# A change to a kernel

A Trainium2 kernel in raw Bass. Each change is traced through the code before it is run; then its result is given, and at the end why.

## The inputs

From the reference program:

~~~python
D_MODEL = 1024
BATCH = 1
SEQ = 128
DEPTH = 1
DEC_BATCH = 1
DEC_SEQ = 1024
PAST_LEN = 256
GRID_W = 64
HEAD_DIM = 64
N_HEADS = D_MODEL // HEAD_DIM
N_KV_HEADS = N_HEADS // 4
KV_GROUP = N_HEADS // N_KV_HEADS
ROPE_THETA = 10000.0
Q_BLOCK = 128
R_DK = 128
R_HEADS = D_MODEL // R_DK
R_DV = D_MODEL // R_HEADS
CHUNK = 64
D_FF = 2816
EPS = 1e-6
ATT_W = N_HEADS * HEAD_DIM
KV_W = N_KV_HEADS * HEAD_DIM
REC_K = R_HEADS * R_DK
REC_V = R_HEADS * R_DV
IN_WIDTHS = (ATT_W, KV_W, KV_W, REC_K, REC_K, REC_K, REC_V, REC_V, D_MODEL, D_MODEL)
IN_W = sum(IN_WIDTHS)
IN_SPLITS = tuple(int(s) for s in np.cumsum(IN_WIDTHS)[:-1])
kernel_name = "hybrid_gqa_hgrn2_diffusion_step"
_drawn_inputs = setup_inputs
def setup_inputs(seed: int = 0) -> dict:
    key = jax.random.key(seed)
    ks = jax.random.split(key, 24)
    d = D_MODEL
    def nrm(k, shape, s):
        return jax.random.normal(k, shape, jnp.float32) * s
    return {
        "x_prompt": nrm(ks[0], (BATCH, SEQ, d), 1.0),
        "x_sample": nrm(ks[1], (DEC_BATCH, DEC_SEQ, d), 1.0),
        "c": nrm(ks[2], (DEC_BATCH, d), 1.0),
        "cache_k": nrm(ks[3], (DEC_BATCH, DEPTH, PAST_LEN, N_KV_HEADS, HEAD_DIM), 1.0),
        "cache_v": nrm(ks[4], (DEC_BATCH, DEPTH, PAST_LEN, N_KV_HEADS, HEAD_DIM), 1.0),
        "state_hgrn": nrm(ks[5], (DEC_BATCH, DEPTH, 2, R_HEADS, R_DK, R_DV), 0.5),
        "c_ctx": nrm(ks[6], (d,), 1.0),
        "ada_w": nrm(ks[7], (DEPTH, d, 6 * d), 0.5 * d ** -0.5),
        "ada_b": nrm(ks[8], (DEPTH, 6 * d), 0.02),
        "norm1": 1.0 + nrm(ks[9], (DEPTH, d), 0.02),
        "norm2": 1.0 + nrm(ks[10], (DEPTH, d), 0.02),
        "w_in": nrm(ks[11], (DEPTH, d, IN_W), d ** -0.5),
        "q_norm": 1.0 + nrm(ks[12], (DEPTH, HEAD_DIM), 0.02),
        "k_norm": 1.0 + nrm(ks[13], (DEPTH, HEAD_DIM), 0.02),
        "hgrn_lb_logits": nrm(ks[14], (2, DEPTH + 1, REC_K), 0.1),
        "hgrn_norm": 1.0 + nrm(ks[15], (DEPTH, R_DV), 0.02),
        "w_o": nrm(ks[16], (DEPTH, d, d), d ** -0.5),
        "w_up": nrm(ks[17], (DEPTH, d, 2 * D_FF), d ** -0.5),
        "conv_w": nrm(ks[18], (DEPTH, 3, 2 * D_FF), 3 ** -0.5),
        "conv_b": nrm(ks[19], (DEPTH, 2 * D_FF), 0.02),
        "w_down": nrm(ks[20], (DEPTH, D_FF, d), D_FF ** -0.5),
        "final_norm": 1.0 + nrm(ks[21], (d,), 0.02),
    }
def setup_inputs(seed=0):
    import zlib
    import numpy as np
    out = dict(_drawn_inputs(seed))
    spreads = {}
    factors = {'cache_k': 8.0,
     'cache_v': 8.0,
     'state_hgrn': 8.0,
     'norm1': 2.889,
     'norm2': 8.0,
     'q_norm': 8.0,
     'k_norm': 7.841,
     'hgrn_norm': 8.0,
     'conv_b': 8.0,
     'final_norm': 7.484}
    for name, (base, spread) in spreads.items():
        noise = np.random.default_rng([zlib.crc32(name.encode()), seed]).standard_normal(out[name].shape)
        drawn = base * np.exp(spread * noise) if base else spread * noise
        out[name] = __import__('jax').numpy.asarray(drawn.astype(out[name].dtype))
    for name, factor in factors.items():
        out[name] = (out[name] * factor).astype(out[name].dtype)
    return out
~~~

## The kernel

This version passes the check below. Parts that the changes do not touch are left out, as marked.

~~~python
from contextlib import ExitStack
import concourse.bass as bass
from concourse import mybir
F32 = mybir.dt.float32
F32R = mybir.dt.float32r
BF16 = mybir.dt.bfloat16
ALU = mybir.AluOpType
ACT = mybir.ActivationFunctionType
LN_EXP = "natural_log_exp_and_others"
AX_X = mybir.AxisListType.X
P = 128
D = 1024
KC = D // P
T_CTX, T_LAT = 128, 1024
T = T_CTX + T_LAT
# ... lines 16 to 18 left out
HEAD = 64
NKV, GQ = 4, 4
PAST = 256
NKC = NT + PAST // P
CH = 64
# ... lines 24 to 33 left out
        self.eng, self.sem, self.base, self.n = eng, sem, base, 0
# ... lines 35 to 46 left out
def build(nc, a, outs):
    y_prompt, y_sample, out_k, out_v, out_state = outs
    rec_dram = nc.dram_tensor("rec_scratch", (RH, P, T), F32, kind="Internal").ap()
    mix_dram = nc.dram_tensor("mix_scratch", (KC, P, T), F32, kind="Internal").ap()
# ... lines 51 to 64 left out
        def sem(name):
            sems.append(nc.alloc_semaphore(name))
            return sems[-1]
# ... lines 68 to 339 left out
def phase1(nc, a, sem, W, w_in64, HH, HL, ident, ones, lb, lb1, lb1n, rgain, w_in, rec_dram, out_state, spent, MOD, A2, C2, SEL):
    with ExitStack() as ctx:
# ... lines 342 to 399 left out
        with nc.Block() as block:
# ... lines 401 to 728 left out
            def _(dve):
# ... lines 730 to 747 left out
                def gates(h, behind_mod=False):
# ... lines 749 to 774 left out
                def chain_states(r):
# ... lines 776 to 778 left out
                    for j in range(NT):
                        dve.wait_ge(kv_done, r * NT + j + 1)
                        for d, order in enumerate((FWD, BWD)):
# ... lines 782 to 786 left out
                            nc.vector.scalar_tensor_tensor(S[:, d, nxt, :], S[:, d, c, :], EL[:, d, c:c + 1], kvps[:, j % 2, d * P:(d + 1) * P],
                                                           ALU.mult, ALU.add).then_inc(st[d], 1)
                            count[d] += 1
                        assert count == [links(0, j), links(1, j)]
                def mask_scores(r, tiles=range(NT)):
                    for j in tiles:
# ... lines 793 to 803 left out
                        nc.vector.tensor_tensor(AM[CH:P, j % 2, CH:P], AM[CH:P, j % 2, CH:P], AM[CH:P, j % 2, P:P + CH], ALU.add).then_inc(a_out, 1)
# ... lines 805 to 847 left out
def phase2(nc, a, sem, W, w_o, HH, HL, ident, w_in, w_in64, rec_dram, mix_dram, out_k, out_v, ps, spent):
    with ExitStack() as ctx:
# ... lines 850 to 857 left out
        KH = sb("keys_hi2", [P, NKC * P], F32R)
# ... lines 859 to 867 left out
        ATT = sb("attn_t", [P, 2, T])
        ZA = sb("za_gate", [P, 2, T])
# ... lines 870 to 876 left out
        R1P, R2P = (ATT[:, :, :].rearrange("p a t -> p (a t)")[:, i * 3 * QK:(i + 1) * 3 * QK].rearrange("p (t c) -> p t c", t=3)
# ... lines 878 to 885 left out
        B_S, B_F, B_X, B_ST, B_PV, B_PROJ = 0, 1, 2, 3, 6, 6
        raw_in = [sem("a_raw_in0"), sem("a_raw_in1")]
        w_hi, w_split = sem("a_w_hi"), sem("a_w_split")
# ... lines 889 to 901 stand in the diff
        lx_mul, lx_add, lx_hi, lv_mul, lv_add, lv_hi = (sem("a_lx_mul"), sem("a_lx_add"), sem("a_lx_hi"),
                                                        sem("a_lv_mul"), sem("a_lv_add"), sem("a_lv_hi"))
        ck_in, cv_in, kv_store, const_in, set_ok = sem("a_ck_in"), sem("a_cv_in"), sem("a_kv_store"), sem("a_const_in"), sem("a_set_ok")
        NS = 9
        NSTEP = NKV * NS
        PER_KV = 1 + 10 * (NS - 1)
# ... lines 908 to 922 left out
        def keys(s):
            return range(0, 1) if s % NS == 0 else range(1, NKC)
# ... lines 925 to 929 left out
        def tile_of(s):
            kv, n = step_of(s)
            return n + 1 if kv + 1 < NKV and 1 <= n <= 7 else None
        def gates_of(s):
# ... lines 934 to 940 stand in the diff
        PIECES = [(0, 0), (0, 1), (1, 0), (1, 1), (0, 2), (2, 0), (2, 1), (3, 0), (3, 1), (2, 2)]
        NP = len(PIECES)
        PIECES_AT = [(0, 1), (2,), (3, 4), (5,), (6, 7), (8,), (9,), (), (), ()]
        for s in range(NSTEP):
            kv, n = step_of(s)
            if n == 0 and kv + 1 < NKV:
# ... lines 947 to 954 left out
            if n < 8:
                S_USES += [(("p", s + 1, p), (B_S, B_X)[p % 2]) for p in range(NP)]
            elif kv + 1 < NKV:
                S_USES += [(u, B_S) for u in (("k", kv + 1, 0), ("c", s + 1), ("k", kv + 1, 1), ("k", kv + 1, 2), ("k", kv + 1, 3))]
# ... lines 959 to 961 left out
        S_FREE, held = {}, {B_S: 0, B_X: 0}
        for i, (u, bank) in enumerate(S_USES):
            S_FREE[u] = held[bank]
# ... lines 965 to 970 stand in the diff
            @block.sync
            def _(sp):
# ... lines 973 to 992 left out
                def load_cache(kv):
                    if kv:
                        sp.wait_ge(s_done, S_AT["k", kv - 1, 3] + 1)
# ... lines 996 to 998 left out
                def store_kv(kv):
                    sp.wait_ge(rope_ok, NS * kv + 1)
                    sp.dma_start(out_k[0, 0].rearrange("t h d -> h t d")[kv], QKV[:, 0, 4 * HEAD:5 * HEAD]).then_inc(kv_store, 16)
                    sp.dma_start(out_v[0, 0].rearrange("t h d -> h t d")[kv], QKV[:, 0, 5 * HEAD:6 * HEAD]).then_inc(kv_store, 16)
                def merge(kv):
# ... lines 1004 to 1012 stand in the diff
                load(2)
# ... lines 1014 to 1027 left out
                load_cache(3)
                store_kv(3)
# ... lines 1030 to 1035 stand in the diff
                    sp.dma_start(MIXED, mix_dram[k]).then_inc(mixed_in, 16)
                def load_ahead(j):
# ... lines 1038 to 1050 left out
                sp.wait_ge(kv_store, 32 * NKV)
                for j in range(2):
                    sp.dma_start(REC[:, j, :], rec_dram[2 * (NKV - 1) + j]).then_inc(last_rec, 16)
                load_ahead(4)
                sp.wait_ge(pre_in, 32)
                sp.wait_ge(kv_store, 32 * NKV)
            @block.gpsimd
            def _(pool):
# ... lines 1059 to 1081 left out
                def newton(c0, c1):
# ... lines 1083 to 1086 left out
                    nc.gpsimd.tensor_scalar(v, v, 1.0 / HEAD, EPS, ALU.mult, ALU.add).then_inc(nw_ch, 1)
# ... lines 1088 to 1091 left out
                    nc.gpsimd.tensor_scalar(t, t, -0.5, 1.5, ALU.mult, ALU.add).then_inc(nw_ch, 1)
# ... lines 1093 to 1101 left out
                def rope_products(kv, t):
                    pool.wait_ge(xg_ok, 3 + NS * (kv - 1) + t + 1)
# ... lines 1104 to 1106 left out
                    pool.wait_ge(rope_ok, NS * kv + t)
# ... lines 1108 to 1139 left out
                def refine_inverse(s):
                    pool.wait_ge(r_chk, s + 1)
                    nc.gpsimd.tensor_scalar(RN[:, :], RN[:, :], -1.0, 2.0, ALU.mult, ALU.add).then_inc(r_ref, 1)
                    pool.wait_ge(r_ref, 2 * s + 1)
                    nc.gpsimd.tensor_tensor(RR[:, :], RR[:, :], RN[:, :], ALU.mult).then_inc(r_ref, 1)
                def split_mixed(k):
                    pool.wait_ge(mixed_in, 16 * (k + 1))
                    pool.wait_ge(f_done, F_AT["g", NKV - 1, 5] + 1)
# ... lines 1148 to 1150 left out
                def last_mix(c):
                    t0, t1 = LAST_COLS[c]
                    pool.wait_ge(att_ok, NS * (NKV - 1) + t1 // P)
                    if c == 0:
                        pool.wait_ge(za_sig, NKV)
                        pool.wait_ge(last_rec, 32)
                    x, rows = ATT[:, :, t0:t1], slice(2 * (NKV - 1), 2 * NKV)
                    nc.gpsimd.tensor_tensor(x, x, ZA[:, :, t0:t1], ALU.mult).then_inc(lx_mul, 1)
# ... lines 1159 to 1184 left out
                for s in range(NSTEP):
                    kv, n = step_of(s)
                    more = kv + 1 < NKV
# ... lines 1188 to 1225 left out
            def _(pe):
# ... lines 1227 to 1261 left out
                def gate_part(kv, n, k0, k1):
                    if k0 == 0:
                        if n % NG == 0:
                            pe.wait_ge(w_split, UNIT_AT["g", kv, n // NG] + 1)
                        pe.wait_ge(f_out, F_AT["g", kv, n])
                    m = gate_group(F[:, 0:G], kv, n, k0, k1)
                    if k1 == KC:
                        m.then_inc(f_done, 1)
                def key_transposes(kv, g):
                    pe.wait_ge(s_out, S_FREE["k", kv, g])
                    pe.wait_ge(rope_ok, NS * kv + min(3 * g + 3, NT))
# ... lines 1273 to 1278 left out
                    m.then_inc(s_done, 1)
# ... lines 1280 to 1291 left out
                    m.then_inc(x_done, 1)
# ... lines 1293 to 1298 stand in the diff
                        m = nc.tensor.matmul(bank[:, h * P:(h + 1) * P], QT1[:, s % 2, h * P:(h + 1) * P], KH[:, 0:P], start=True, stop=True)
                    m.then_inc(s_done, 1)
                def max_piece(s, p):
# ... lines 1302 to 1307 stand in the diff
                    q = lambda h: QT1[:, s % 2, h * P:(h + 1) * P]
                    if part == 2:
                        for i in range(2):
                            m = nc.tensor.matmul(bank[:, i * 2 * P:(i + 1) * 2 * P], q(h + i), KH[:, 9 * P:11 * P], start=True, stop=True)
                    else:
                        m = nc.tensor.matmul(bank, q(h), KH[:, P + part * 512:P + (part + 1) * 512], start=True, stop=True)
                    m.then_inc(s_done, 1)
                def scores_t(s, i):
                    x = chunk(s, i)
                    if i == 0:
                        pe.wait_ge(x_out, X_AT["m", s] + 1)
                        pe.wait_ge(s_out, S_AT["k", s // NS, 0 if s % NS == 0 else 3] + 1)
# ... lines 1320 to 1326 left out
                def weighted(s, i):
# ... lines 1328 to 1333 left out
                    pe.wait_ge(v_ok, 2 * (s // NS) + (1 if c < 5 else 2))
# ... lines 1335 to 1388 left out
                def step(s):
                    kv, n = step_of(s)
                    t, gates = tile_of(s), gates_of(s)
                    more = kv + 1 < NKV
                    for i in range(10):
                        if i < 8:
                            scores_t(s, i + 2)
                        if n < 8:
# ... lines 1397 to 1408 left out
                            if len(gates) == 2 and i < 4:
                                gate_part(kv, gates[0], *TILE_AT[i])
                            if gates and i in GATE_AT:
                                gate_part(kv, gates[-1], *GATE_AT[i])
                            if i == 7:
                                q_max_part(s + 1)
# ... lines 1415 to 1420 stand in the diff
                                key_transposes(kv + 1, i // 2 - 1)
                            weighted(s, i)
                            if more and i == 5:
                                q_max_part(s + 1)
                            if more and i == 8:
# ... lines 1426 to 1428 left out
                for s in range(NSTEP):
                    if s % NS == 0:
# ... lines 1431 to 1433 left out
                pe.wait_ge(ml_ok, 2 * (NKV - 1))
                pe.wait_ge(lx_lo, 1)
                pe.wait_ge(s_out, len(S_USES))
# ... lines 1437 to 1442 left out
            def _(act):
# ... lines 1444 to 1451 left out
                def projected_out(t):
                    act.wait_ge(proj_done, t + 1)
                    nc.scalar.activation(QKV[:, t, :], ps[:, B_PROJ + t % 2, 0:G], ACT.Copy).then_inc(proj_out, 1)
# ... lines 1455 to 1459 left out
                def first_gate_out(n):
                    act.wait_ge(proj_done, NT + n + 1)
                    u, g = divmod(n, NG)
# ... lines 1463 to 1469 stand in the diff
                        nc.scalar.activation(z, ps[:, B_F, 0:G], ACT.Copy).then_inc(f_out, 1)
                        return
                    nc.scalar.activation(z, ps[:, B_F, 0:G], ACT.Exp, scale=-1.0).then_inc(f_out, 1)
                    act.wait_ge(f_out, F_AT["g", kv, n] + 1)
                    nc.scalar.activation(z, z, ACT.Ln, bias=V1[:, 0, HEAD:HEAD + 1].bitcast(F32)).then_inc(za_ln, 1)
                    act.wait_ge(za_ln, n + 1)
                    m = nc.scalar.activation(z, z, ACT.Exp, scale=-1.0)
                    if n == 5:
                        m.then_inc(za_sig, 1)
                def tile_out(kv, t):
                    act.wait_ge(f_done, F_AT["t", kv, t] + 1)
                    act.wait_ge(qs2_ok, NS * kv + t + 1)
# ... lines 1482 to 1484 left out
                    if t >= 2:
                        act.wait_ge(rope_ok, NS * (kv + 1) + t - 1)
                    nc.scalar.activation(R1[:, t % 2], ps[:, B_F, 0:QK], ACT.Square).then_inc(sq_ok, 1)
                    nc.scalar.activation(QKV[:, t, :], ps[:, B_F, 0:G], ACT.Copy).then_inc(f_out, 1)
# ... lines 1489 to 1496 stand in the diff
                        act.wait_ge(st_done, last_chunk(s - 2) + 1)
                    nc.scalar.activation(QT1[:, s % 2, :], ps[:, B_X, :], ACT.Copy).then_inc(x_out, 1)
                def q_max_out(s):
# ... lines 1500 to 1502 left out
                    nc.scalar.activation(QT2[:, s % 2, :], ps[0:HEAD + 1, B_X, :], ACT.Copy).then_inc(x_out, 1)
# ... lines 1504 to 1519 left out
                def gate_sigmoid(kv):
                    act.wait_ge(f_out if kv else proj_out, F_AT["g", kv, 5] + 1 if kv else NT + 6)
                    nc.scalar.activation(ZA[:, :, :], ZA[:, :, :], ACT.Sigmoid).then_inc(za_sig, 1)
# ... lines 1523 to 1573 left out
                def step(s):
                    kv, n = step_of(s)
                    t, gates = tile_of(s), gates_of(s)
                    more = kv + 1 < NKV
                    for i in range(10):
                        if t is not None and i == 4:
                            tile_out(kv, t)
                        if len(gates) == 2 and i == 4:
# ... lines 1582 to 1588 stand in the diff
                        if n == 8 and more:
                            if i == 1:
# ... lines 1591 to 1604 left out
                        if more and n == 1 and i == 1:
# ... lines 1606 to 1610 left out
                            norm_exp(5 * (t % 2), 5 * (t % 2) + 5)
                    if n == 8 and more:
# ... lines 1613 to 1618 stand in the diff
                    else:
                        step(s)
                inverse_ln(NSTEP - 1)
                inverse_exp(NSTEP - 1)
                for c in (2, 3):
                    t0, t1 = LAST_COLS[c]
                    act.wait_ge(lv_add, c - 1)
                    nc.scalar.activation(HH[:, 2 * (NKV - 1):2 * NKV, t0:t1], ATT[:, :, t0:t1], ACT.Copy).then_inc(lv_hi, 1)
            @block.vector
            def _(dve):
# ... lines 1629 to 1633 left out
                def head_sums(x, c0, c1):
                    sums[0] += 1
                    dve.wait_ge(sq_ok, sums[0])
                    nc.vector.tensor_reduce(SS[:, c0:c1], x, AX_X, ALU.add).then_inc(ss_ok, 1)
# ... lines 1638 to 1652 left out
                def tile_gain(kv, t):
                    m = norm_gain(QKV[:, t, 0:QK].rearrange("p (h d) -> p h d", d=HEAD), 5 * (t % 2), 5 * (t % 2) + 5, 1)
                    m.then_inc(xg_ok, 1)
                    if t == 0:
                        dve.wait_ge(xg_ok, 3 + NS * (kv - 1) + 1)
                        dve.sem_inc(rope_ok, 1)
                def tile_rope(kv, t):
# ... lines 1660 to 1670 stand in the diff
                    nc.vector.tensor_reduce(MX[:, :, 0], bank, AX_X, ALU.max, negate=True).then_inc(s_out, 1)
                    dve.wait_ge(s_out, S_AT["c", s] + 1)
                    dve.wait_ge(qs2_ok, s + 1)
                    nc.vector.tensor_copy(QS2[:, :, HEAD], MX[:, :, 0]).then_inc(mx_ok, 1)
                def row_max(s, p):
                    dve.wait_ge(s_done, S_AT["p", s, p] + 1)
                    h, part = PIECES[p]
                    bank = ps[:, (B_S, B_X)[p % 2], :]
# ... lines 1679 to 1682 left out
                    m.then_inc(s_out, 1)
                def put_max(s):
                    dve.wait_ge(s_out, S_AT["p", s, NP - 1] + 1)
# ... lines 1686 to 1696 left out
                    m.then_inc(r_chk, 1)
                def normalise(s):
# ... lines 1699 to 1704 stand in the diff
                                                    ps[0:HEAD, B_PV + s % 2, :].rearrange("p (j b q) -> p b j q", j=2, b=2)[:, par],
                                                    RR[:, :].rearrange("p (j b q) -> p b j q", j=2, b=2)[:, par], ALU.mult)
                    m.then_inc(att_ok, 1)
                def gate(kv):
                    dve.wait_ge(att_ok, NS * (kv + 1))
# ... lines 1710 to 1719 stand in the diff
                    norm_gain(x.rearrange("p t (h d) -> p t h d", d=HEAD), 0, 15, 3).then_inc(xg_ok, 1)
# ... lines 1721 to 1728 left out
                    nc.vector.tensor_tensor(QKV[:, t0:3 * g + 3, 0:QK], R1P[:, t0 - 3 * g:3, :], R2P[:, t0 - 3 * g:3, :], ALU.add).then_inc(rope_ok, 3)
# ... lines 1730 to 1753 left out
                def step(s):
                    kv, n = step_of(s)
                    t = tile_of(s)
                    more = kv + 1 < NKV
                    for i in range(10):
# ... lines 1759 to 1775 left out
                        elif more and i == 8:
# ... lines 1777 to 1780 left out
                        if i == 0 and n == 1 and more:
                            tile_sums(kv + 1, 1)
# ... lines 1783 to 1791 stand in the diff
                            tile_sums(kv + 1, t)
                        if i == 6:
                            if more and 1 < n < 8 and tile_of(s - 1) is not None:
# ... lines 1795 to 1797 left out
                        if i == 7 and n == 1 and more:
                            tile_rope(kv + 1, 1)
                        if i == 8 and n == 1:
# ... lines 1801 to 1806 stand in the diff
                    if s % NS == 0:
# ... lines 1808 to 1810 left out
                def last_mix(c):
                    t0, t1 = LAST_COLS[c]
                    dve.wait_ge(att_ok, NS * (NKV - 1) + t1 // P)
                    if c == 2:
                        dve.wait_ge(za_sig, NKV)
                        dve.wait_ge(last_rec, 32)
                    x = ATT[:, :, t0:t1]
                    nc.vector.tensor_tensor(x, x, ZA[:, :, t0:t1], ALU.mult).then_inc(lv_mul, 1)
                    dve.wait_ge(lv_mul, c - 1)
                    nc.vector.tensor_tensor(x, x, REC[:, :, t0:t1], ALU.add).then_inc(lv_add, 1)
# ... lines 1821 to 1829 left out
                nc.vector.tensor_scalar(RN[:, :], RN[:, :], -1.0, 2.0, ALU.mult, ALU.add).then_inc(r_ref, 1)
# ... lines 1831 to 1836 left out
def phase3(nc, a, sem, W, HH, HL, MOD, CW, A2, w_o, w_up, w_down, ident, ones, y_prompt, y_sample, ps, x1_dram, g_dram, gate_dram):
    with ExitStack() as ctx:
# ... lines 1839 to 1858 left out
        with ExitStack() as late:
            Y2 = sb("y_rows", [P, 3, D], F32, late)
            FN = sb("final_gain", [P, D], F32, late)
            G2B = sb("gate_rows", [P, 2, D], F32, late)
            ZB = sb("gated_down", [P, 3, D], F32, late)
# ... lines 1864 to 1902 left out
        wd_hi, wd_ok = sem("d_w_hi"), sem("d_w_ok")
        g_in = [sem(f"d_g_in{i}") for i in range(3)]
        gd_hi, gd_ok, d_done, tile_done, z_out = sem("d_g_hi"), sem("d_g_ok"), sem("d_done"), sem("d_tile_done"), sem("d_z_out")
        fn_in, x1_in = sem("y_gain_in"), [sem(f"y_x1_in{i}") for i in range(3)]
        z_seven, z_add, sq, sq_last, root, rs, yo = sem("y_add_seven"), sem("y_add"), sem("y_sq"), sem("y_sq_last"), sem("y_root"), sem("y_rs"), sem("y_out")
        st = [sem(f"y_store{i}") for i in range(3)]
        eps_ok = sem("y_eps_ok")
        C_A, C_D, C_P, C_G = 3, 6, 1, 2
        F, NB = FB - 1, FB - 2
# ... lines 1912 to 1923 left out
        with nc.Block() as block:
            @block.sync
            def _(sp):
# ... lines 1927 to 1992 left out
                def load_x1(t):
                    if t >= 3:
                        sp.wait_ge(st[t % 3], 16 * (t // 3))
                    sp.dma_start(Y2[:, t % 3, :], x1_dram[t]).then_inc(x1_in[t % 3], 16)
                def store_y(t, made, cols=slice(0, D)):
                    sp.wait_ge(yo, made)
                    sp.dma_start(y_prompt[0][:, cols] if t == 0 else y_sample[0, (t - 1) * P:t * P, cols], Y2[:, t % 3, cols]).then_inc(st[t % 3], 16)
# ... lines 2000 to 2018 left out
                for d in range(4, ND):
# ... lines 2020 to 2029 left out
                    if g and f == 9:
                        for i in range(3):
                            store_y(3 * (g - 1) + i, 3 * (g - 1) + i + 1)
                    if 12 <= f < 15:
                        load_x1(3 * g + f - 12)
                store_y(6, 7)
                store_y(8, 8, slice(0, 512))
                store_y(8, 9, slice(512, D))
                store_y(7, 10)
                for i in range(3):
                    sp.wait_ge(st[i], 64 if i == 2 else 48)
            @block.gpsimd
            def _(pool):
# ... lines 2043 to 2059 left out
                def add_square(g, j):
# ... lines 2061 to 2064 left out
                    nc.gpsimd.tensor_tensor(ACC, ACC, SQ[:, j % 2, :], ALU.add).then_inc(acc_ok, 1)
# ... lines 2066 to 2078 left out
                def three_sums(sums):
                    nc.gpsimd.tensor_tensor(ST[:, 0], W_RAW[:, 1, K1], W_RAW[:, 1, K2], ALU.add).then_inc(w_sum, 1)
# ... lines 2081 to 2109 left out
                with pool.Fori(0, NB - 1) as r:
                    weights(r + 2, r * 4 + 4, r * 7 + 7, r * 16 + 64)
                for d in range(ND):
                    pool.wait_ge(wd_hi, d + 1)
                    nc.gpsimd.tensor_tensor(WDL[d % 4], WDR[d % 2], WDH[d % 4].bitcast(F32), ALU.subtract).then_inc(wd_ok, 1)
                pool.wait_ge(z_out, 16)
                pool.wait_ge(x1_in[1], 48)
                nc.gpsimd.tensor_tensor(Y2[:, 1, :], Y2[:, 1, :], ZB[:, 1, :], ALU.add).then_inc(z_seven, 1)
            @block.tensor
            def _(pe):
                def out_group(g, j):
                    n = KC * g + j
                    if n < 2:
# ... lines 2123 to 2276 left out
            def _(act):
# ... lines 2278 to 2328 left out
                def up_first(n):
# ... lines 2330 to 2333 left out
                    nc.scalar.activation(U[:, s, g * G:(g + 1) * G], ps[:, n % UP_BANKS, 0:G], ACT.Copy).then_inc(up_out, 1)
                def sum_high(p, i):
                    act.wait_ge(sum_ok[p], (3, 2, 4)[i])
                    rows, cols = ((K2, N2[p]), (K1, N2[p]), (K2, N1[p]))[i]
                    nc.scalar.activation(BXH[:, i, :, p * Q:(p + 1) * Q], X1[:, rows, cols], ACT.Copy).then_inc(sum_hi[p], 1)
                def first_copy(p, g):
                    act.wait_ge(prod, 7 * g + (C_P + 1))
                    nc.scalar.activation(TMP[:, p, :], ps[:, p, 0:Q], ACT.Copy).then_inc(act_ev, 1)
                def last_sum_high(p):
                    act.wait_ge(up_done, 11 + p)
                    act.wait_ge(sum_ok[p], 4)
                    nc.scalar.activation(HH[:, K1, N2[p]], X1[:, K1, N1[p]], ACT.Copy).then_inc(sum_hi[p], 1)
# ... lines 2346 to 2355 left out
                def high(i, sums, landed):
# ... lines 2357 to 2360 left out
                    nc.scalar.activation(SLOT_H[i], SRC[i], ACT.Copy).then_inc(w_hi, 1)
# ... lines 2362 to 2407 left out
                def down_high(d):
# ... lines 2409 to 2413 left out
                    nc.scalar.activation(WDH[d % 4], WDR[d % 2], ACT.Copy).then_inc(wd_hi, 1)
                def gated_high(d):
# ... lines 2416 to 2420 left out
                    nc.scalar.activation(GHL[:, d % 4, 0, :], GR[:, d % 3, :], ACT.Copy).then_inc(gd_hi, 1)
                def taken(r, p, more, last=False, first=False):
# ... lines 2423 to 2445 left out
                    nc.scalar.activation(U[:, 0, N1[p]], ps[:, p, 0:Q], ACT.Copy).then_inc(act_ev, 1)
# ... lines 2447 to 2452 left out
                    taken(r, 1, True)
                taken(NB - 1, 0, False)
                taken(NB - 1, 1, False, True)
                def mean_root(t):
                    if t == 7:
                        act.wait_ge(z_seven, 1)
                    else:
                        act.wait_ge(z_add, 2 * t + 2)
                    nc.scalar.activation(ZB[:, t % 3, :], Y2[:, t % 3, :], ACT.Square, accum_out=SS[:, t:t + 1]).then_inc(sq, 1)
                    act.wait_ge(sq, t + 1)
                    nc.scalar.activation(RS[:, t:t + 1], SS[:, t:t + 1], ACT.Sqrt, scale=1.0 / D, bias=EPSB[:, 0:1]).then_inc(root, 1)
                def last_square(half):
                    cols = slice(half * 512, half * 512 + 512)
                    act.wait_ge(z_add, 15 + half)
                    nc.scalar.activation(ZB[:, 2, cols], Y2[:, 2, cols], ACT.Square, accum_out=SS[:, 8 + half:9 + half]).then_inc(sq_last, 1)
                down_high(1)
                act.wait_ge(dve_ev, C_D + 10 * NB)
                act.wait_ge(act_ev, C_A + 4 * NB)
# ... lines 2471 to 2475 left out
                for d in range(3, ND):
                    down_high(d)
                    gated_high(d)
                    g, f = divmod(d, FB)
                    if g and 4 <= f < 7:
                        mean_root(3 * (g - 1) + f - 4)
                mean_root(6)
                last_square(0)
                mean_root(7)
                last_square(1)
                act.wait_ge(sq_last, 3)
                nc.scalar.activation(RS[:, 8:9], SS[:, 9:10], ACT.Sqrt, scale=1.0 / D, bias=SS[:, 8:9]).then_inc(root, 1)
            @block.vector
            def _(dve):
# ... lines 2490 to 2539 left out
                def tap(p, f, s, k):
                    c0, c1 = OUT[p]
                    for r0, r1 in RANGES:
                        t0, t1 = max(c0, r0 + (k == 0)), min(c1, r1 - (k == 2))
                        if t0 < t1:
                            c = C[:, s, t0:t1]
                            nc.vector.scalar_tensor_tensor(c, U[:, s, t0 + k - 1:t1 + k - 1], CW[:, k, bass.ds(f + s * FB, 1)],
                                                           c, ALU.mult, ALU.add).then_inc(taps, 1)
# ... lines 2548 to 2587 left out
                def taken(r, p, last=False, first=False):
# ... lines 2589 to 2596 left out
                    nc.vector.tensor_tensor(TMP[:, 2, :], ps[:, 2, 0:Q], TMP[:, p, :], ALU.add).then_inc(dve_ev, 1)
# ... lines 2598 to 2600 left out
                    nc.vector.tensor_tensor(TMP[:, 3, :], ps[:, 3, 0:Q], TMP[:, 2, :], ALU.add).then_inc(dve_ev, 1)
# ... lines 2602 to 2604 left out
                    nc.vector.tensor_tensor(U[:, 1, N2[p]], ps[:, 4 + p, 0:Q], TMP[:, 3, :], ALU.add).then_inc(dve_ev, 1)
# ... lines 2606 to 2613 left out
                    nc.vector.tensor_tensor(U[:, 1, N1[p]], ps[:, 6, 0:Q], TMP[:, 3, :], ALU.add).then_inc(dve_ev, 1)
                    dve.wait_ge(prod, 7 * g + (C_P + 7))
                    nc.vector.tensor_tensor(U[:, 0, N2[p]], ps[:, 4 + p, 0:Q], TMP[:, 2, :], ALU.add).then_inc(dve_ev, 1)
# ... lines 2617 to 2623 left out
                def z_rows(t, half):
                    g, i = divmod(t, 3)
                    if half == 0:
# ... lines 2627 to 2634 left out
                        if t >= 3:
                            dve.wait_ge(sq, t - 2)
# ... lines 2637 to 2639 left out
                    nc.vector.tensor_tensor(ZB[:, i, cols], ps[:, SETS[t % 4][half], :], G2B[:, 1 if t else 0, cols], ALU.mult).then_inc(z_out, 1)
                def add_rows(t, half):
                    i = t % 3
                    cols = slice(half * 512, half * 512 + 512)
                    dve.wait_ge(z_out, 2 * t + half + 1)
                    dve.wait_ge(x1_in[i], 16 * (t // 3 + 1))
                    nc.vector.tensor_tensor(Y2[:, i, cols], Y2[:, i, cols], ZB[:, i, cols], ALU.add).then_inc(z_add, 1)
                def normed_rows(t, made, halves=(slice(0, D),)):
                    dve.wait_ge(root, t + 1)
                    nc.vector.reciprocal(RS[:, t:t + 1], RS[:, t:t + 1]).then_inc(rs, 1)
                    dve.wait_ge(rs, made)
                    for cols in halves:
                        nc.vector.scalar_tensor_tensor(Y2[:, t % 3, cols], Y2[:, t % 3, cols], RS[:, t:t + 1], FN[:, cols], ALU.mult, ALU.mult).then_inc(yo, 1)
# ... lines 2653 to 2655 left out
                for d in range(3, ND):
# ... lines 2657 to 2665 left out
                    if g and f == 2:
                        z_rows(t0 + 2, 0)
                        z_rows(t0 + 2, 1)
                        add_rows(t0 + 1, 0)
                        add_rows(t0 + 1, 1)
                    if g and f == 3:
                        add_rows(t0 + 2, 0)
                        add_rows(t0 + 2, 1)
                    if g and 5 <= f < 8:
                        normed_rows(t0 + f - 5, t0 + f - 4)
                z_rows(6, 0)
                z_rows(6, 1)
                add_rows(6, 0)
                add_rows(6, 1)
                z_rows(7, 0)
                z_rows(7, 1)
                normed_rows(6, 7)
                z_rows(8, 0)
                dve.wait_ge(z_out, 17)
                dve.wait_ge(x1_in[2], 48)
                nc.vector.tensor_tensor(Y2[:, 2, 0:512], Y2[:, 2, 0:512], ZB[:, 2, 0:512], ALU.add).then_inc(z_add, 1)
                z_rows(8, 1)
                dve.wait_ge(z_out, 18)
                nc.vector.tensor_tensor(Y2[:, 2, 512:D], Y2[:, 2, 512:D], ZB[:, 2, 512:D], ALU.add).then_inc(z_add, 1)
                dve.wait_ge(sq_last, 1)
                nc.vector.tensor_scalar(SS[:, 8:9], SS[:, 8:9], 1.0 / D, EPS, ALU.mult, ALU.add).then_inc(sq_last, 1)
                normed_rows(8, 8, (slice(0, 512), slice(512, D)))
                normed_rows(7, 9)
_INS = ["x_prompt", "x_sample", "c", "cache_k", "cache_v", "state_hgrn", "c_ctx", "ada_w", "ada_b", "norm1", "norm2",
        "w_in", "q_norm", "k_norm", "hgrn_lb_logits", "hgrn_norm", "w_o", "w_up", "conv_w", "conv_b", "w_down", "final_norm"]
_OUTS = [(1, T_CTX, D), (1, T_LAT, D), (1, 1, T_CTX, NKV, HEAD), (1, 1, T_CTX, NKV, HEAD), (1, 1, 2, RH, P, P)]
def shape_constants():
    import numpy as np
    s, t = np.arange(P)[:, None], np.arange(P)[None, :]
    half = t[:, 0:CH]
    mask = np.concatenate([np.where(t < CH, s >= t, s <= t), np.where(s < CH, s <= half, s - CH >= half)], axis=1).astype(np.float32)
    half, grid_w = HEAD // 2, 64
    inv = (1.0 / (10000.0 ** (np.arange(0, half, 2, dtype=np.float32) / np.float32(half)))).astype(np.float32)
# ... lines 2704 to 2723 left out
~~~

## The check

Each version is built for the chip and then run in the instruction-level simulator with its race detector on. The run must end, and the outputs must be finite and agree with the reference within bounds. A version can fail by a data race, a semaphore race, a deadlock, NaN or inf, wrong values, a read of memory that it has not written, or a refusal by the build. The simulator fills memory that was never written with NaN and refuses most reads of bytes that still belong to an earlier tile. The race detector takes semaphore waits and drains, with what follows from them, as order. Queue order serves between TensorE's matmuls and transposes, except in the row-tile case below; on another engine it does not order a compute instruction's write after an earlier compute instruction's read, whatever the distance. It also counts as data races, when nothing orders them, two engines on one PSUM bank and 32-partition quadrant, reads included; two matmuls from different row tiles of one tiling mode into one bank and quadrant; and two Pool instructions in which different Q7 cores both read or both write the same 16 partitions, the cores being counted from each operand's start partition. A wait on an engine's compute instruction covers its earlier compute instructions. Most reads of SBUF or PSUM bytes last written under another tensor's name are refused, padding included.

## Change 1, to the kernel above

~~~diff
--- before.py
+++ after.py
@@ -889,13 +889,14 @@
         proj_done, proj_out = sem("a_proj_done"), sem("a_proj_out")
         x_done, x_out = sem("a_x_done"), sem("a_x_out")
         f_done, f_out = sem("a_f_done"), sem("a_f_out")
-        s_done, s_out, kh_out = sem("a_s_done"), sem("a_s_out"), sem("a_kh_out")
+        s_done, s_out, kh_out, kh_up = sem("a_s_done"), sem("a_s_out"), sem("a_kh_out"), sem("a_kh_up")
         sq_ok, ss_ok, rt_ok, nw_ch, rs_ok = sem("a_sq_ok"), sem("a_ss_ok"), sem("a_rt_ok"), sem("a_newton_chain"), sem("a_rs_ok")
         n_ch, xg_ok, rot_ok, rope_ok = sem("a_norm_chain"), sem("a_gain_ok"), sem("a_rot_ok"), sem("a_rope_ok")
         qs1_ok, qs2_ok, mx_ok = sem("a_qs1_ok"), sem("a_qs2_ok"), sem("a_mx_ok")
         v_hi, v_ok = sem("a_v_hi"), sem("a_v_ok")
         st_done, ex_done, lo_done, pv_done = sem("a_st_done"), sem("a_ex_done"), sem("a_lo_done"), sem("a_pv_done")
         r_ln, r_est, r_chk, r_ref, att_ok = sem("a_r_ln"), sem("a_r_est"), sem("a_r_chk"), sem("a_r_ref"), sem("a_att_ok")
+        mix_head = sem("a_mix_head")
         za_ln, za_sig, za_mul, rec_in, mix_ok, mix_store = sem("a_za_ln"), sem("a_za_sig"), sem("a_za_mul"), sem("a_rec_in"), sem("a_mix_ok"), sem("a_mix_store")
         mixed_in, mh_ok, ml_ok, last_rec = sem("a_mixed_in"), sem("a_mixed_hi"), sem("a_mixed_lo"), sem("a_last_rec")
         lx_lo, pre_in = sem("a_lx_lo"), sem("a_pre_in")
@@ -934,7 +935,7 @@
             kv, n = step_of(s)
             if kv + 1 == NKV:
                 return {0: (0,), 1: (1,), 2: (2, 3), 3: (4, 5)}.get(n, ())
-            return (n - 2,) if kv >= 1 and 2 <= n <= 7 else ()
+            return (n - 2 if n < 8 else 5,) if kv >= 1 and n in (2, 3, 4, 5, 6, 8) else ()
         LAST_COLS = [(0, G), (G, 2 * G), (2 * G, 8 * P), (8 * P, T)]
         X_USES, F_USES = [("q", 0), ("m", 0), ("q", 1)], []
         S_USES = [(("k", 0, g), B_S) for g in range(4)] + [(("c", 0), B_S)]
@@ -965,6 +966,7 @@
             held[bank] = i + 1
         TILE_AT = [(0, 2), (2, 4), (4, 6), (6, KC)]
         GATE_AT = {4: (0, 1), 5: (1, 2), 6: (2, 4), 7: (4, 6), 8: (6, 8)}
+        LAST_GATE_AT = {1: (0, 2), 2: (2, 4), 7: (4, 6), 8: (6, 8)}
         def key_group(g):
             return range(3 * g, min(3 * g + 3, NKC))
         with nc.Block() as block:
@@ -1004,9 +1006,12 @@
                     for j in range(2):
                         sp.wait_ge(za_mul, 2 * kv + j + 1)
                         sp.dma_start(ZA[:, j, :], rec_dram[kv * 2 + j]).then_inc(rec_in, 16)
+                    sp.wait_ge(mix_ok, 3 * kv + 1)
                     for j in range(2):
-                        sp.wait_ge(mix_ok, 2 * kv + j + 1)
-                        sp.dma_start(mix_dram[kv * 2 + j], ATT[:, j, :]).then_inc(mix_store, 16)
+                        sp.dma_start(mix_dram[kv * 2 + j][:, 0:P], ATT[:, j, 0:P]).then_inc(mix_head, 16)
+                    for j in range(2):
+                        sp.wait_ge(mix_ok, 3 * kv + j + 2)
+                        sp.dma_start(mix_dram[kv * 2 + j][:, P:T], ATT[:, j, P:T]).then_inc(mix_store, 16)
                 load(0)
                 load(1)
                 load_cache(0)
@@ -1030,6 +1035,7 @@
                 for m in (15, 16):
                     load(m)
                 merge(2)
+                sp.wait_ge(mix_head, 32 * (NKV - 1))
                 sp.wait_ge(mix_store, 32 * (NKV - 1))
                 def load_mixed(k):
                     sp.wait_ge(ml_ok if k else rope_ok, k if k else NS * NKV)
@@ -1293,6 +1299,7 @@
                 def context_scores(s):
                     pe.wait_ge(x_out, X_AT["q", s] + 1)
                     pe.wait_ge(kh_out, 4 * (s // NS) + 1)
+                    pe.wait_ge(kh_up, 4 * (s // NS) + 1)
                     pe.wait_ge(s_out, S_FREE["c", s])
                     bank = ps[:, B_S, :]
                     for h in range(GQ):
@@ -1302,6 +1309,7 @@
                     if p == 0:
                         pe.wait_ge(x_out, X_AT["q", s] + 1)
                         pe.wait_ge(kh_out, 4 * (s // NS) + 4)
+                        pe.wait_ge(kh_up, 4 * (s // NS) + 4)
                     pe.wait_ge(s_out, S_FREE["p", s, p])
                     h, part = PIECES[p]
                     bank = ps[:, (B_S, B_X)[p % 2], :]
@@ -1415,6 +1423,8 @@
                         else:
                             if more and i == 0:
                                 key_transposes(kv + 1, 0)
+                            if gates and i in LAST_GATE_AT:
+                                gate_part(kv, gates[0], *LAST_GATE_AT[i])
                             if more and i == 2:
                                 context_scores(s + 1)
                             if more and i in (4, 6, 8):
@@ -1463,7 +1473,7 @@
                     nc.scalar.activation(ZA[:, u, g * G:(g + 1) * G], ps[:, B_PROJ + (NT + n) % 2, 0:G], ACT.Copy).then_inc(proj_out, 1)
                 def gate_out(kv, n):
                     act.wait_ge(f_done, F_AT["g", kv, n] + 1)
-                    act.wait_ge(mix_ok, 2 * kv)
+                    act.wait_ge(mix_ok, 3 * kv)
                     u, g = divmod(n, NG)
                     z = ZA[:, u, g * G:(g + 1) * G]
                     if kv < NKV - 1:
@@ -1489,8 +1499,7 @@
                 def keys_out(kv, g):
                     act.wait_ge(s_done, S_AT["k", kv, g] + 1)
                     w = len(key_group(g)) * P
-                    nc.scalar.activation(KH[0:HEAD, 3 * g * P:3 * g * P + w], ps[0:HEAD, B_S, 0:w], ACT.Copy)
-                    nc.scalar.activation(KH[HEAD:P, 3 * g * P:3 * g * P + w], ps[0:HEAD, B_S, 0:w], ACT.Copy).then_inc(kh_out, 1)
+                    nc.scalar.activation(KH[0:HEAD, 3 * g * P:3 * g * P + w], ps[0:HEAD, B_S, 0:w], ACT.Copy).then_inc(kh_out, 1)
                 def q_out(s):
                     act.wait_ge(x_done, X_AT["q", s] + 1)
                     if s >= 2:
@@ -1582,7 +1591,7 @@
                             gate_out(kv, gates[0])
                         if not more and n == 1 and i == 4:
                             gate_out(kv, 0)
-                        if gates and i == 9:
+                        if gates and i == 9 and n < 8:
                             gate_out(kv, gates[-1])
                         if n < 8 and i == 8:
                             q_max_out(s + 1)
@@ -1613,6 +1622,8 @@
                         keys_out(kv + 1, 3)
                     if s + 2 < NSTEP:
                         q_out(s + 2)
+                    if gates and n == 8:
+                        gate_out(kv, gates[0])
                 for s in range(NSTEP):
                     if s % NS == 0:
                         context_step(s)
@@ -1660,11 +1671,12 @@
                     dve.wait_ge(rot_ok, 3 + (NS - 1) * (kv - 1) + t)
                     nc.vector.tensor_tensor(QKV[:, t, 0:QK], R1[:, t % 2], R2, ALU.add).then_inc(rope_ok, 1)
                 def keys_low(kv, g):
-                    dve.wait_ge(kh_out, 4 * kv + g + 1)
                     w = len(key_group(g)) * P
                     cols = slice(3 * g * P, 3 * g * P + w)
+                    dve.wait_ge(kh_out, 4 * kv + g + 1)
                     nc.vector.tensor_tensor(KL[0:HEAD, cols], ps[0:HEAD, B_S, 0:w], KH[0:HEAD, cols].bitcast(F32),
                                             ALU.subtract).then_inc(s_out, 1)
+                    nc.vector.tensor_copy(KH[HEAD:P, cols], KH[0:HEAD, cols]).then_inc(kh_up, 1)
                 def context_max(s):
                     dve.wait_ge(s_done, S_AT["c", s] + 1)
                     bank = ps[:, B_S, :].rearrange("p (h k) -> p h k", h=GQ)
@@ -1699,6 +1711,8 @@
                     kv, n = step_of(s)
                     dve.wait_ge(r_ref, 2 * s + 2)
                     if n == 0:
+                        dve.wait_ge(mix_head, 32 * kv)
+                    if n == 1:
                         dve.wait_ge(mix_store, 32 * kv)
                     for par in range(2):
                         m = nc.vector.tensor_tensor(ATT[par * HEAD:(par + 1) * HEAD, :, n * P:(n + 1) * P],
@@ -1710,10 +1724,12 @@
                     dve.wait_ge(za_sig, kv + 1)
                     for j in range(2):
                         nc.vector.tensor_tensor(ATT[:, j, :], ATT[:, j, :], ZA[:, j, :], ALU.mult).then_inc(za_mul, 1)
+                def add_recurrent_head(kv):
+                    dve.wait_ge(za_mul, 2 * kv + 2)
+                    dve.wait_ge(rec_in, 32 * kv + 32)
+                    nc.vector.tensor_tensor(ATT[:, :, 0:P], ATT[:, :, 0:P], ZA[:, :, 0:P], ALU.add).then_inc(mix_ok, 1)
                 def add_recurrent(kv, j):
-                    dve.wait_ge(za_mul, 2 * kv + j + 1)
-                    dve.wait_ge(rec_in, 32 * kv + 32)
-                    nc.vector.tensor_tensor(ATT[:, j, :], ATT[:, j, :], ZA[:, j, :], ALU.add).then_inc(mix_ok, 1)
+                    nc.vector.tensor_tensor(ATT[:, j, P:T], ATT[:, j, P:T], ZA[:, j, P:T], ALU.add).then_inc(mix_ok, 1)
                 head_sums(R1P[:, :, :].rearrange("p t (h d) -> p (t h) d", d=HEAD), 0, 15)
                 for g in range(3):
                     x = QKV[:, 3 * g:3 * g + 3, 0:QK]
@@ -1783,9 +1799,9 @@
                         if i == 1:
                             check_inverse(s - 1)
                             if n == 1 and kv:
-                                add_recurrent(kv - 1, 0)
-                        if i == 2 and n == 1 and kv:
-                            add_recurrent(kv - 1, 1)
+                                add_recurrent_head(kv - 1)
+                        if i == 7 and n == 1 and kv:
+                            add_recurrent(kv - 1, 0)
                         if i == 3 and n == 1 and more:
                             tile_gain(kv + 1, 1)
                         if i == 5 and t is not None:
@@ -1801,6 +1817,8 @@
                             normalise(s - 1)
                         if i == 9 and t is not None:
                             tile_gain(kv + 1, t)
+                        if i == 9 and n == 1 and kv:
+                            add_recurrent(kv - 1, 1)
                     if n == 8 and more:
                         keys_low(kv + 1, 3)
                 for s in range(NSTEP):
~~~

### Trace

1. The diff, hunk by hunk.
 - New semaphores `kh_up` and `mix_head`.
 - `gates_of`: for kv 1 and 2, gate 5 moves from n = 7 to n = 8; kv 3 is unchanged. `LAST_GATE_AT` is new.
 - SP `merge`: one wait on `mix_ok` 3kv+1, two head stores of columns 0:P on `mix_head`, then two tail stores of P:T on `mix_store`. A `mix_head` wait precedes `load_mixed`.
 - PE: `kh_up` waits in `context_scores` and `max_piece`; `gate_part` calls in the n = 8 branch.
 - ACT: `gate_out` waits for `mix_ok` 3kv; `keys_out` drops its write to KH[64:128]; gate 5 is evacuated at the end of n = 8.
 - DVE: `keys_low` copies KH[0:64] to KH[64:128]; `normalise` waits on `mix_head` at n = 0 and `mix_store` at n = 1; `add_recurrent` becomes a head add at i = 1 and tails at i = 7 and i = 9 of n = 1.

2. KH upper half: legality and first read. The copy has one SBUF input on partitions 0..63 and output on 64..127, same F32R dtype, so the two-input quadrant hang condition in the Trainium skill's VectorE page does not apply. Its source is covered by `dve.wait_ge(kh_out, 4 * kv + g + 1)`. `context_scores` for kv waits `kh_up` 4kv+1 and reads chunk 0, in group 0. `max_piece` at p = 0 waits 4kv+4 before it reads chunks 1..10. Each reader is served.

3. Does `scores_t` read the upper half too early? It waits on `s_out`, now incremented before the copy. However, `max_piece(s, 0)` runs on PE in step s-1, with `kh_up` 4kv+4, before `scores_t(s, ...)`. For n = 0 the earlier `context_scores(s)` waits 4kv+1. PE's wait persists for what follows, so this closes.

4. Is the upper half rewritten while still read? At n = 8 the transposes of group 0 come after `scores_t(s, 2)`, so chunks 1 and 2 have been read; group 1 (chunks 3..5) at i = 4 follows scores through index 6; group 3 (chunks 9, 10) at i = 8 follows index 9. The chain is `s_done` to ACT, `kh_out` to DVE, then the copy. ACT's next lower-half write follows PE work that waited `kh_up`. Closed.

5. ATT and DRAM stores. For kv = 0: head add gives `mix_ok` 1, tails 2 and 3. SP's waits are 1, 2, 3; for kv = 2 they are 7, 8, 9. `mix_head` and `mix_store` each gain 32 per kv. `normalise` of n = 0 at i = 8 of n = 1 waits `mix_head` 32kv and writes only columns 0:P, which the tails do not touch. `normalise` of n = 1 waits `mix_store` 32kv, after both tails. Before the mixed loads SP waits 96 on both, so both parts have landed.

6. ZA is now read until i = 9 of n = 1. Who overwrites it? `gate_out(kv, n)` waits `act.wait_ge(mix_ok, 3 * kv)`, the last tail add of kv-1. No race follows. For kv = 1 and 2 the first `gate_out` is at n = 2, i = 9, after DVE's n = 1; no cycle appears there.

7. For kv = 3 the gates begin earlier: `{0: (0,), 1: (1,), 2: (2, 3), 3: (4, 5)}`. ACT has `if not more and n == 1 and i == 4: gate_out(kv, 0)`. That call now waits `mix_ok` >= 9. The count stands at 6 after kv 1's data, reaches 7 at DVE i = 1 of (3, 1), 8 at i = 7, and 9 only at `if i == 9 and n == 1 and kv: add_recurrent(kv - 1, 1)`. Before the change ACT waited for 6 of the old count, reached at DVE i = 2. Can DVE reach i = 9 while ACT stands at i = 4?

8. PE during (3, 1). `gates` is (1,), so `if gates and i in GATE_AT` at i = 4 calls `gate_part(3, 1, 0, 1)`. With k0 = 0 it executes `pe.wait_ge(f_out, F_AT["g", kv, n])`, the evacuation of the bank's earlier use. Bank F is a single bank, and in kv 3 `tile_of` is None, so the use before gate 1 is gate 0. Its `f_out` increment is the Exp of `gate_out(3, 0)`, which follows the blocked `mix_ok` wait. PE therefore stops at i = 4.

9. What has PE issued by then? `PIECES_AT` gives pieces 0,1 / 2 / 3,4 / 5 / 6,7 for i = 0..4. Piece 8 belongs to i = 5 and piece 9 to i = 6. Even if pieces of i = 4 precede the gate part, pieces 8 and 9 are not issued. The score pieces feed `row_max`, whose first line is `dve.wait_ge(s_done, S_AT["p", s, p] + 1)`.

10. Where does DVE call `row_max`? The call lines (1759 to 1775) are left out. They sit in the i loop ahead of the printed i tests, and the same schedule must supply `put_max` for PE's `q_max_part(s + 1)` at i == 7 and ACT's `q_max_out(s + 1)` at i == 8. With piece 8 taken around i = 5 and piece 9 around i = 6, DVE waits there and meets neither the tail add at i = 7 nor the one at i = 9. The cycle is: ACT `mix_ok` 9 needs DVE i = 9; DVE needs pieces 8 and 9 from PE; PE needs `f_out` of gate 0; ACT holds that.

11. A second link closes the same ring: ACT, stopped at i = 4, issues no later exponentials, and PE's later `weighted` calls need them. The exact lead of the exponentials is left out, but the gate link alone stops PE at i = 4.

12. Moved gate 5. At n = 8 PE runs it in pieces at i = 1, 2, 7, 8, and ACT evacuates after the loop. The place of `gate_sigmoid` in the left-out lines decides whether it follows; `za_sig` is needed by `gate` of the finished kv. The printed lines show no failure here.

13. Weighing. The KH copy, the split stores and the ZA reuse are ordered. The fault is the `mix_ok` 3*kv wait in `gate_out(3, 0)`: ACT at n = 1, i = 4 waits for DVE at i = 9, while PE at i = 4 waits for ACT and DVE waits for PE. It does not depend on timing; an unseen part is DVE's `row_max` placement, which the neighbouring schedule fixes closely. The forecast is a hang in the last key-value group.

Verdict before the run: it deadlocks (chance of passing: 5 in 100).

### Result

The version deadlocked.

~~~text
DeadlockException: Deadlock detected!
simulate(): machine quiescent with 21 timeline(s) still parked — deadlock:
  core 0 I-11732: parked on SemWait { wait: SyncWait { sync_type: semaphore, id: 218, ant_name: Some("a_mix_ok"), wait_mode: sem_ge_imm, wait_value: Some(9), wait_reg: None }, receive_overhead_ns: 8 }
  core 0 I-13983: parked on SemWait { wait: SyncWait { sync_type: semaphore, id: 205, ant_name: Some("a_ex_done"), wait_mode: sem_ge_imm, wait_value: Some(251), wait_reg: None }, receive_overhead_ns: 11 }
  core 0 I-3267: parked on SemWait { wait: SyncWait { sync_type: semaphore, id: 218, ant_name: Some("a_mix_ok"), wait_mode: sem_ge_imm, wait_value: Some(8), wait_reg: None }, receive_overhead_ns: 0 }
  core 0 I-4219: parked on SemWait { wait: SyncWait { sync_type: semaphore, id: 182, ant_name: Some("a_x_done"), wait_mode: sem_ge_imm, wait_value: Some(60), wait_reg: None }, receive_overhead_ns: 35 }
  core 0 I-8983: parked on SemWait { wait: SyncWait { sync_type: semaphore, id: 185, ant_name: Some("a_f_out"), wait_mode: sem_ge_imm, wait_value: Some(40), wait_reg: None }, receive_overhead_ns: 29 }
[cut]
~~~

## Trying a fix

Steps 7 to 9 found it: `a_mix_ok` 9 is the wait in `gate_out(3, 0)`, `a_f_out` 40 the one before `gate_part(3, 1, 0, 1)`. SP's `a_mix_ok` 8 shows neither tail ran. Group 3 needs both tails early; a lower wait could not serve, since tail 0 reads gate 0's columns.

~~~diff
--- before.py
+++ after.py
@@ -1801,5 +1801,8 @@
                             if n == 1 and kv:
                                 add_recurrent_head(kv - 1)
-                        if i == 7 and n == 1 and kv:
+                                if not more:
+                                    add_recurrent(kv - 1, 0)
+                                    add_recurrent(kv - 1, 1)
+                        if i == 7 and n == 1 and kv and more:
                             add_recurrent(kv - 1, 0)
                         if i == 3 and n == 1 and more:
@@ -1818,5 +1821,5 @@
                         if i == 9 and t is not None:
                             tile_gain(kv + 1, t)
-                        if i == 9 and n == 1 and kv:
+                        if i == 9 and n == 1 and kv and more:
                             add_recurrent(kv - 1, 1)
                     if n == 8 and more:
~~~

In step (3, 1) all three additions now stand at i = 1, before the pieces that PE withholds, so `mix_ok` reaches 9 and ACT can leave `gate_out(3, 0)`. The total stays 9 and the tails inherit the head's waits on `za_mul` and `rec_in`. Groups 1 and 2 keep the late tails. The remaining risk is a race or a second stall in the last group that the first one hid, such as around the moved gate or the key copy; it looks small. Chance of passing: 87 in 100.

The patched version passed the check.

The run confirms that the ring is gone and that no race or second stall showed; the patched version was not run on a chip. The patch cures the fault. It gives up the late tails in step (3, 1) only. "Group 3 needs both tails early" is too strong: with tail 0 alone early, a wait for 8 would cover `gate_out(3, 0)`, since tail 1 reads row 1 of `ZA` and gate 0 writes row 0; the gates of row 1 would still have to wait for 9.

## Why change 1 failed

The deciding rule comes from the code: each engine's stream stops at an unmet wait, so an increment placed behind work that needs something the waiting engine issues after that wait never comes. Before the change the adds stood at i = 1 and i = 2 of n = 1, and the wait of `gate_out(3, 0)` for 6 was met before DVE needed anything that ACT issues after i = 4. A chip would hang too.

The trace in hindsight. Step 7 decided it, and step 8's PE wait agrees with the run.

Step 10 names the wrong stop where it says of pieces 8 and 9 that "DVE waits there": the message has a wait on `a_ex_done` for 251, likely DVE's, so DVE likely waits for ACT directly. Step 13's "DVE waits for PE" rests on the same reading. Step 11's missing exponentials were then the nearer link, though it attached them to PE's `weighted`.

Step 10 rested on left-out lines, as it said. The first result settles that DVE does not reach the tail add at i = 7. Step 12 left the place of `gate_sigmoid` open; the printed lines still do not show it, but the patched version passed with gate 5 moved.

To carry over. When an increment is moved later in one engine's step, check for every group, the last one too, that each waiter's position in its own stream does not precede work the moving engine needs first.
